# A change to a kernel

A Trainium2 kernel in Tile for eight cores. Each change is traced through the code before it is run; then its result is given, and at the end why.

## The inputs

From the reference program:

~~~python
D_MODEL = 1024
BATCH = 1
SEQ = 256
DEPTH = 2
N_MEM = 256
EPS = 1e-6
DA_HEADS = 8
DA_HEAD_DIM = 64
DA_V_DIM = 2 * DA_HEAD_DIM
DA_WIDTH = DA_HEADS * DA_V_DIM
DA_QK_COLS = DA_HEADS * 2 * DA_HEAD_DIM
DA_LAMBDA_STD = 0.1
Q_BLOCK = 128
SSM_EXPAND = 2
SSM_INNER = SSM_EXPAND * D_MODEL
SSM_HEAD_DIM = 64
SSM_HEADS = SSM_INNER // SSM_HEAD_DIM
SSM_GROUPS = 4
SSM_STATE = 128
SSM_CONV = 5
SSM_CHUNK = 128
SSM_BC_COLS = SSM_GROUPS * SSM_STATE
SSM_CONV_CH = SSM_INNER + 2 * SSM_BC_COLS
SSM_DT_COLS = 2 * SSM_HEADS
DT_MIN = 0.001
DT_MAX = 0.1
XA_HEADS = 4
XA_HEAD_DIM = D_MODEL // XA_HEADS
XA_WIDTH = XA_HEADS * XA_HEAD_DIM
N_BRANCH = 3
GATE_COLS = N_BRANCH * D_MODEL
IN_SIZES = (DA_QK_COLS, DA_QK_COLS, DA_WIDTH, SSM_INNER, SSM_CONV_CH, SSM_DT_COLS, XA_WIDTH, GATE_COLS)
IN_COLS = sum(IN_SIZES)
BRANCH_IN = DA_WIDTH + SSM_INNER + XA_WIDTH
FFN_HIDDEN = -(-8 * D_MODEL // (3 * 256)) * 256
kernel_name = "hybrid_diffattn_bimamba2_memxattn_encoder"
~~~

The reference program's inputs, by name, type and shape, before any split over the cores:

~~~text
x: bfloat16 [1, 256, 1024]
mem: bfloat16 [1, 256, 1024]
mix_norm_g: bfloat16 [2, 1024]
w_in: bfloat16 [2, 1024, 12352]
da_lambda_q1: bfloat16 [2, 64]
da_lambda_k1: bfloat16 [2, 64]
da_lambda_q2: bfloat16 [2, 64]
da_lambda_k2: bfloat16 [2, 64]
da_subln_g: bfloat16 [2, 128]
ssm_conv_w: bfloat16 [2, 5, 3072]
ssm_conv_b: bfloat16 [2, 3072]
ssm_dt_bias: bfloat16 [2, 2, 32]
ssm_A_log: bfloat16 [2, 2, 32]
ssm_D: bfloat16 [2, 32]
ssm_norm_g: bfloat16 [2, 2048]
mem_norm_g: bfloat16 [2, 1024]
w_mem_kv: bfloat16 [2, 1024, 2048]
w_branch: bfloat16 [2, 4096, 1024]
w_out: bfloat16 [2, 1024, 1024]
ffn_norm_g: bfloat16 [2, 1024]
w_ffn_in: bfloat16 [2, 1024, 5632]
w_ffn_out: bfloat16 [2, 2816, 1024]
final_norm_g: bfloat16 [1024]
~~~

## The kernel

This version passes the check below. Parts that the changes do not touch are left out, as marked.

~~~python
import math
import random
import numpy as np
import ml_dtypes
from contextlib import ExitStack
import concourse.bass as bass
from concourse import mybir
BF = mybir.dt.bfloat16
F32 = mybir.dt.float32
FR = mybir.dt.float32r
AF = mybir.ActivationFunctionType
ALU = mybir.AluOpType
AX = mybir.AxisListType.X
P = 128
T = 256
D = 1024
KC = 8
# ... lines 18 to 22 left out
HL = HID // 8
HT = (128, 128, 96)
# ... lines 25 to 29 left out
    one = np.ones((P, P))
# ... lines 31 to 36 left out
class Plan:
    def __init__(self, banks=8):
        self.ops, self.banks = {}, banks
    def add(self, name, eng, dur, deps, fn, alloc=None, free=(), at=0.0, tail=0.0):
        assert name not in self.ops, name
        self.ops[name] = dict(eng=eng, dur=dur, deps=tuple(deps), fn=fn, alloc=alloc, free=tuple(free), at=at, tail=tail)
    def schedule(self, prio, lat):
# ... lines 44 to 46 left out
        while left:
            best = None
            for n in left:
# ... lines 50 to 53 left out
                for d in o["deps"]:
                    t = done.get(d)
                    if t is None:
# ... lines 57 to 61 left out
                else:
                    st = max(rdy, free_at.get(o["eng"], 0.0))
                    key = (round(st, 3), -prio[n])
                    if best is None or key < best[0]:
                        best = (key, n, st)
            if best is None:
# ... lines 68 to 74 left out
            order.append(n)
        return end, order
    def run(self, lat=0.15, tries=400):
        ops = self.ops
        succ = {n: [] for n in ops}
        for n, o in ops.items():
            for d in o["deps"]:
                succ[d].append(n)
# ... lines 83 to 90 left out
        names = sorted(ops)
# ... lines 92 to 101 left out
def kernel(tc, ins, outs):
    nc = tc.nc
    G = [list(range(8))]
    V, S, Q, TE = nc.vector, nc.scalar, nc.gpsimd, nc.tensor
# ... lines 106 to 114 left out
    with (
        tc.sbuf_pool(name="cst", bufs=1) as cp,
        tc.sbuf_pool(name="wts", bufs=1) as wp,
        tc.sbuf_pool(name="rcv", bufs=1) as rp,
        tc.sbuf_pool(name="wrk", bufs=1) as sp,
        tc.psum_pool(name="psum", bufs=8) as pp_,
        nc.allow_non_contiguous_dma(reason="small parameter loads"),
    ):
        def mm(shape=(P, 512), dt=F32, name="ps"):
            return pp_.tile(list(shape), dt, name=name, tag="ps")
        pjt = ddt = sct = mm
# ... lines 126 to 129 left out
        S.dma_start(out=cst[:], in_=ctab_d[:, :])
        ident, UFw, UBw = cst[:, 0:P], cst[:, P:3 * P], cst[:, 2 * P:4 * P]
        LE, ONE, GE = cst[:, P:2 * P], cst[:, 2 * P:3 * P], cst[:, 3 * P:4 * P]
        prA = cp.tile([8, P], BF, name="prA")
        S.dma_start(out=prA[:], in_=ins["mix_norm_g"][0].rearrange("(c p) -> c p", p=P))
# ... lines 135 to 141 left out
        gfin = cp.tile([P, P], BF, name="gfin")
# ... lines 143 to 151 left out
        def wslice(dst, src, o, n):
            return SY.dma_start(out=dst, in_=src[:, bass.ds(o, n)].rearrange("(k p) c -> p k c", p=P))
        WOFF = dict(v=(OV, 1), B=(OB, 0), C=(OC, 0), x=(OX, 2), q=(OQ, 1), k=(OK, 1), z=(OZ, 2), xq=(OXQ, 3))
        def ld_w(W, l, n):
            wi = ins["w_in"][l]
            if n == "vd":
                w = W[n] = wp.tile([P, KC, 136], BF, name="w_vd")
# ... lines 159 to 162 left out
            if n == "g":
                w = W[n] = wp.tile([P, KC, 384], BF, name="w_g")
# ... lines 165 to 168 left out
            w = W[n] = wp.tile([P, KC, c], BF, name="w_" + n)
            return [wslice(w[:], wi, o + base, c)]
        def ld_kv(l):
            kv = wp.tile([P, KC, 384], BF, name="w_kv")
# ... lines 173 to 175 left out
        def ld_wb(R, l):
            R["wb"] = wp.tile([P, 32, P], BF, name="w_b")
            return [SY.dma_start(out=R["wb"][:, 8 * i:8 * i + 8],
                                 in_=ins["w_branch"][l, 1024 * i:1024 * i + 1024, bass.ds(pid * P, P)].rearrange("(k p) c -> p k c", p=P))
                    for i in (0, 3, 1, 2)]
        def ld_of(R, l):
            R["wo"] = wp.tile([P, KC, P], BF, name="w_o")
            r = [wslice(R["wo"][:], ins["w_out"][l], pid * P, P)]
            R["fi"] = wp.tile([P, KC, 2, HL], BF, name="w_fi")
            for u in range(2):
                r.append(wslice(R["fi"][:, :, u], ins["w_ffn_in"][l], pid * HL + u * HID, HL))
            return r
        def ld_fo(R, l):
            R["fo"], r = [], []
            fo = ins["w_ffn_out"][l].rearrange("(c r) n -> r c n", c=8)
            for t in range(3):
                w = wp.tile([P, 8, P], BF, name=f"w_fo{t}")
                r.append(SY.dma_start(out=w[0:HT[t]], in_=fo[128 * t:128 * t + HT[t], :, bass.ds(pid * P, P)]))
                R["fo"].append(w)
            return r
        win, rest = {}, {}
        ld_w(win, 0, "vd")
        SY.dma_start(out=dtb[:], in_=ins["ssm_dt_bias"][:, :, bass.ds(pid * 4, 4)].rearrange("l d h -> (l d) h").unsqueeze(0).broadcast_to([P, 4, 4]))
        SY.dma_start(out=alg[:], in_=ins["ssm_A_log"][:, :, bass.ds(pid * 4, 4)].rearrange("l d h -> (l d) h").unsqueeze(0).broadcast_to([P, 4, 4]))
# ... lines 200 to 213 left out
        SY.dma_start(out=slp[:], in_=slope_d[bass.ds(pid, 1), :].broadcast_to([P, 1]))
        SY.dma_start(out=dist[:].rearrange("p a b -> p (a b)"), in_=dtab_d[:, :])
        ld_w(win, 0, "q")
        ld_w(win, 0, "k")
        SY.dma_start(out=dsr[:], in_=ins["ssm_D"][:, bass.ds(pid * 4, 4)].unsqueeze(0).broadcast_to([P, DEPTH, 4]))
        ld_w(win, 0, "z")
        for i, nm in enumerate(("da_lambda_q1", "da_lambda_k1", "da_lambda_q2", "da_lambda_k2")):
            SY.dma_start(out=lams[:, i], in_=ins[nm][:, :].unsqueeze(0).broadcast_to([P, DEPTH, 64]))
        ld_w(win, 0, "xq")
        ld_w(win, 0, "g")
        SY.dma_start(out=xow[:], in_=ins["x"][0][:, bass.ds(pid * P, P)].rearrange("(t p) d -> p t d", p=P))
        SY.dma_start(out=gfin[:], in_=ins["final_norm_g"][bass.ds(pid * P, P)].unsqueeze(0).broadcast_to([P, P]))
        ld_wb(rest, 0)
        ld_of(rest, 0)
        ld_fo(rest, 0)
        mhalf = cp.tile([P, 8], F32, name="mhalf")
        V.memset(mhalf[:], -0.5)
        onesf = cp.tile([P, P], F32, name="onesf")
        V.memset(onesf[:], 1.0)
        onesr = cp.tile([P, P], FR, name="onesr")
        V.tensor_copy(onesr[:], onesf[:])
        onesb = cp.tile([P, T], BF, name="onesb")
        V.memset(onesb[:], 1.0)
        wsrc = cp.tile([P, 512], BF, name="wsrc")
        Q.memset(wsrc[:], 0.0)
        cxs = [cp.tile([P, 2, T + 4], BF, name=f"cx{i}") for i in range(2)]
        for c in cxs:
            V.memset(c[:, :, 0:2], 0.0)
            V.memset(c[:, :, T + 2:T + 4], 0.0)
        dum = cp.tile([1, 2], F32, name="dum")
        V.memset(dum[:], 0.0)
        def preload(fn, src):
            S.activation(dum[0:1, 1:2], src, fn)
        preload(AF.Softplus, dum[0:1, 0:1])
        man = ExitStack()
        tc_man = man.enter_context(tc.manual_schedule(engines={mybir.EngineType.PE, mybir.EngineType.Pool, mybir.EngineType.DVE, mybir.EngineType.Activation}))
        def warm(n, N=256):
            ps = ddt()
            for _ in range(n):
                i = TE.matmul(ps[:, 0:N], lhsT=wsrc[:, 0:P], rhs=wsrc[:, 0:N], start=True, stop=True)
            return i
        def rsq(dst, src, n, N):
            t = sp.tile([P, 8], F32, name="rsqt", bufs=2)
            V.tensor_scalar(t[:, 0:n], src, 1.0 / N, EPS, op0=ALU.mult, op1=ALU.add)
            Q.tensor_tensor(dst, t[:, 0:n], mhalf[:, 0:n], op=ALU.pow)
# ... lines 259 to 266 stand in the diff
            return rb
        warm(20)
        ss0 = sp.tile([P, 2], F32, name="ss0")
        junk = sp.tile([P, D], BF, name="junk", tag="ED")
        xT = cp.tile([P, KC, T], BF, name="xT", tag="xT")
        xL = cp.tile([P, KC, T], BF, name="xL", tag="xL")
        mixgf = cp.tile([P, KC], F32, name="mixgf")
        r_tok = sp.tile([P, 2], F32, name="rtok", bufs=2)
        pxs = [pjt((P, 4, T), BF) for _ in range(2)]
        S.activation(junk[:], xin[:, 0], AF.Square, accum_out=ss0[:, 0:1])
        ps = mm((P, 40), BF)
        TE.transpose(ps[:, 0:8], prA[:], ident[0:8, 0:8])
        V.tensor_copy(mixgf[:], ps[:, 0:8])
        for hf in range(2):
            for t in range(2):
                for c in range(4):
                    TE.transpose(pxs[hf][:, c, t * P:(t + 1) * P], xin[:, t, (4 * hf + c) * P:(4 * hf + c + 1) * P], ident)
        S.activation(junk[:], xin[:, 1], AF.Square, accum_out=ss0[:, 1:2])
        for c in range(KC):
            if c in (1, 4, 6):
                S.activation(xT[:, c], pxs[c // 4][:, c % 4], AF.Copy, scale=mixgf[:, c:c + 1])
            else:
                if c == 3:
                    rsq(r_tok[:], ss0[:], 2, D)
                V.tensor_scalar(xT[:, c], pxs[c // 4][:, c % 4], mixgf[:, c:c + 1], None, op0=ALU.mult)
        Abc = cp.tile([P, DEPTH, 8], F32, name="Abc")
        cwT = cp.tile([P, 4, DEPTH, 5], BF, name="cwT")
        cbT = cp.tile([P, 4, DEPTH], BF, name="cbT")
        cwF = cp.tile([P, 48], F32, name="cwF")
        gtlt = cp.tile([P, 2, P], BF, name="gtlt")
        msk = cp.tile([P, 384], BF, name="msk")
        MFk, MBk = msk[:, 0:T], msk[:, P:3 * P]
        pcl = cp.tile([P, 26], F32, name="pcl")
        cdg = [cp.tile([P, 4, 6, P], BF, name=f"cdiag{l}", tag="xT" if l else "cdiag") for l in range(1)]
        def mask_prep():
            V.tensor_tensor(gtlt[:, 0], ONE, LE, op=ALU.subtract)
            V.tensor_tensor(gtlt[:, 1], ONE, GE, op=ALU.subtract)
            V.tensor_scalar(msk[:], cst[:, P:4 * P], 0.0625, None, op0=ALU.mult)
        def conv_diag1(t):
            for k in range(5):
                i = V.tensor_scalar(cdg[1][:, t, k], ident, cwF[:, 10 * t + 5 + k:10 * t + 6 + k], None, op0=ALU.mult)
            V.tensor_scalar(cdg[1][:, t, 5], ident, cwF[:, 41 + 2 * t:42 + 2 * t], None, op0=ALU.mult)
            return i
# ... lines 310 to 314 left out
        xloc = cp.tile([P, T], F32, name="xloc")
        xsrc = [xT[:, k] for k in range(KC)]
        xlo = [xL[:, k] for k in range(KC)]
# ... lines 318 to 322 left out
        def lam_prep():
# ... lines 324 to 326 left out
            V.tensor_reduce(lsum[:], lprod[:], axis=AX, op=ALU.add)
        def lam_fin():
            V.tensor_tensor(lam[:], lsum[:, 0], lsum[:, 1], op=ALU.subtract)
            for l in range(DEPTH):
                V.tensor_scalar(lam[:, l:l + 1], lam[:, l:l + 1], linit[l], None, op0=ALU.add)
# ... lines 332 to 335 left out
            dv = dsr[:].rearrange("p l (j h) -> p l j h", h=2)
            for hf in range(2):
                V.tensor_scalar(dskq[64 * hf:64 * hf + 64], dv[64 * hf:64 * hf + 64, :, :, hf], 0.25, None, op0=ALU.mult)
        def x_own():
            ps = mm((P, T), BF)
            for t in range(2):
                TE.transpose(ps[:, t * P:(t + 1) * P], xow[:, t], ident)
            V.tensor_copy(xloc[:], ps[:])
        memT = cp.tile([P, KC, T], BF, name="memT")
        rm = cp.tile([P, 2], F32, name="rm")
        rbm = []
        def mem_gl(l, mg, ml, c):
            V.tensor_scalar(mg[:, c], memT[:, c], memg(l, c), None, op0=ALU.mult)
            if ml is not None:
                V.scalar_tensor_tensor(ml[:, c], memT[:, c], memg(l, c), mg[:, c], op0=ALU.mult, op1=ALU.subtract)
        KT = [cp.tile([P, 2, T], FR, name=f"KxT{l}") for l in range(DEPTH)]
        VX = [cp.tile([P, 2, P], BF, name=f"Vx{l}") for l in range(DEPTH)]
        pkv = {}
        def mem_k(l, kv, mg, ml, j):
            ps = pkv["k", j] = mm()
            ms = [m for m in (mg, ml) if m is not None]
            for i, m in enumerate(ms):
                for k in range(KC):
                    TE.matmul(ps[:, 0:T], lhsT=kv[:, k, j * P:(j + 1) * P], rhs=m[:, k], start=i + k == 0, stop=i == len(ms) - 1 and k == KC - 1)
        def mem_ke(l, j):
            return V.tensor_tensor(KT[l][:, j], pkv["k", j][:, 0:T], rbm[0][:], op=ALU.mult)
        def mem_v(l, kv, mg):
            ps = pkv["v"] = mm()
            for t in range(2):
                for k in range(KC):
                    TE.matmul(ps[:, t * P:(t + 1) * P], lhsT=mg[:, k, t * P:(t + 1) * P], rhs=kv[:, k, 256:384], start=k == 0, stop=k == KC - 1)
        def mem_ve(l):
            for t in range(2):
                S.activation(VX[l][:, t], pkv["v"][:, t * P:(t + 1) * P], AF.Copy, scale=rm[:, t:t + 1])
        for l in range(DEPTH):
            e_xa = rp.tile([P, 8, T], BF, name="e_xa")
            e_da = rp.tile([P, 8, T], BF, name="e_da")
            e_sm = [rp.tile([P, 8, T], BF, name=f"e_sm{j}") for j in range(2)]
            e_ss = [rp.tile([P, 8, 2], F32, name=f"e_ss{i}") for i in range(3)]
            e_m = rp.tile([P, 8, T], BF, name="e_m")
            e_x1 = rp.tile([P, 8, T], BF, name="e_x1")
            e_a = [rp.tile([P, 8, T], BF, name=f"e_a{t}") for t in range(3)]
            e_x2 = rp.tile([P, 8, T], BF, name=f"e_x2{l}")
# ... lines 379 to 389 stand in the diff
                def proj_into(o, w, c0, fine=False):
                    srcs = xsrc + xlo if fine else xsrc
                    for i, xx in enumerate(srcs):
                        TE.matmul(o, lhsT=w[:, i % KC, c0:c0 + P], rhs=xx[:, 0:T], start=i == 0, stop=i == len(srcs) - 1)
                rh = sp.tile([P, 2], F32, name="rh", bufs=2)
                r16 = sp.tile([P, 2], F32, name="r16", bufs=2)
                vt = sp.tile([P, 2, P], BF, name="vt")
                dtr = sp.tile([P, 2, 8], F32, name="dtr")
                dtf = sp.tile([P, 2, 8], F32, name="dtf")
                dts = sp.tile([P, 2, 8], BF, name="dts")
                av = sp.tile([P, 2, 8], BF, name="av")
                L_ = [sp.tile([P, 2, 4, P], BF, name=f"L{t}", tag=f"L{t}") for t in range(2)]
                cv = [sp.tile([P, 2, T], BF, name=f"cv{i}") for i in range(2)]
                cvx, cvb = cv
                qT = sp.tile([P, T], FR, name="qT")
                kT = sp.tile([P, T], FR, name="kT")
                ED = sp.tile([P, 2, 4, T], BF, name="ED")
                sz = [sp.tile([P, T], BF, name=f"sz{j}") for j in range(2)]
                cbF = [sp.tile([P, T], BF, name=f"cbF{t}") for t in range(2)]
                cbB = [sp.tile([P, T], BF, name=f"cbB{t}") for t in range(2)]
                xd = sp.tile([P, 2, 2, 4, 64], BF, name="xd")
                msm = [sp.tile([P, T], BF, name=f"msm{j}") for j in range(2)]
                sqs = [sp.tile([P, T], BF, name=f"sq{j}") for j in range(2)]
                mss = sp.tile([P, 2], F32, name="mss")
                gth = sp.tile([P, 2, 384], BF, name="gth")
                jk2 = sp.tile([P, P], BF, name="jk2")
                qx = sp.tile([P, 2, T], FR, name="qx")
                X = {}
                plan = Plan()
                O = plan.add
                at = (lambda t: max(0.0, t - 16.0)) if l == 0 else (lambda t: 0.0)
                w1 = (lambda t: 0.0) if l == 0 else (lambda t: t)
                fine = l == 0
                MMC, H = 0.131, 0.066
                dg = sp.tile([P, 2, P], FR, name="diag")
                rbc = sp.tile([P, T], F32, name="rbc", bufs=2)
                def f_diag():
                    for t in range(2):
                        V.tensor_scalar(dg[:, t], ident, r_tok[:, t:t + 1], None, op0=ALU.mult)
                def f_rbm():
                    X["r"] = mm()
                    TE.matmul(X["r"][:, 0:T], lhsT=onesr[:], rhs=dg[:].rearrange("p a b -> p (a b)"), start=True, stop=True)
# ... lines 432 to 436 left out
                O("rbc", "S", 0.27, ["rmm"], lambda: S.copy(rbc[:], X["r"][:, 0:T]), free=["r"])
                O("rsc", "V", 0.14, [], f_rsc, at=w1(1.6))
                rb2 = rbc[:].unsqueeze(1).broadcast_to([P, 2, T])
                def f_vd():
                    ps = X["vd"] = mm((P, 2, 136))
                    for t in range(2):
                        for k in range(KC):
                            TE.matmul(ps[:, t], lhsT=xsrc[k][:, t * P:(t + 1) * P], rhs=win["vd"][:, k], start=k == 0, stop=k == KC - 1)
                def f_dtr():
                    for t in range(2):
                        V.scalar_tensor_tensor(dtr[:, t], X["vd"][:, t, 128:136], r_tok[:, t:t + 1], dtb[:, 2 * l:2 * l + 2].rearrange("p a b -> p (a b)"), op0=ALU.mult, op1=ALU.add)
                def f_av():
                    V.tensor_tensor(av[:], dtf[:], Abc[:, l].unsqueeze(1).broadcast_to([P, 2, 8]), op=ALU.mult)
                    V.tensor_copy(dts[:], dtf[:])
                def f_vt():
                    for t in range(2):
                        S.activation(vt[:, t], X["vd"][:, t, 0:P], AF.Copy, scale=r_tok[:, t:t + 1])
# ... lines 454 to 459 left out
                if l == 0:
                    O("abe", "S", 0.11, ["pexp"], lambda: S.activation(Abc[:], alg[:].rearrange("p (l d) h -> p l (d h)", d=2), AF.Exp))
                    O("abn", "V", 0.08, ["abe"], lambda: V.tensor_scalar(Abc[:], Abc[:], -1.0, None, op0=ALU.mult))
                    avd.append("abn")
                O("av", "V", 0.16, avd, f_av)
                if l == 0:
                    def f_prb():
                        X["prb"] = mm((P, 48), BF)
                        TE.transpose(X["prb"][:], prB[:], ident[0:48, 0:48])
# ... lines 469 to 472 left out
                    def f_cd(t):
                        def f():
                            Q.tensor_tensor(cdg[0][:, t, 0:5], ident.unsqueeze(1).broadcast_to([P, 5, P]), cwT[:, t, 0].unsqueeze(2).broadcast_to([P, 5, P]), op=ALU.mult)
                            V.tensor_scalar(cdg[0][:, t, 5], ident, cwF[:, 40 + 2 * t:41 + 2 * t], None, op0=ALU.mult)
# ... lines 477 to 482 left out
                    def f_prc():
                        X["prc"] = mm((P, 26), BF)
                        TE.transpose(X["prc"][:], prC[:], ident[0:26, 0:26])
# ... lines 486 to 493 left out
                    def f_xl(c):
                        return lambda: V.scalar_tensor_tensor(xL[:, c], pxs[c // 4][:, c % 4], mixgf[:, c:c + 1], xT[:, c], op0=ALU.mult, op1=ALU.subtract)
                    for c in range(KC):
                        O(f"xl{c}", "V", 0.4, [], f_xl(c), at=1.0, free=["x"] if c % 4 == 3 else [])
                    def f_msq():
                        ssm = X["ssm"] = sp.tile([P, 2], F32, name="ssm")
                        for t in range(2):
                            S.activation(junk[:], mem[:, t], AF.Square, accum_out=ssm[:, t:t + 1])
                    def f_rmd():
                        for t in range(2):
                            V.tensor_scalar(X["mdg"][:, t], ident, rm[:, t:t + 1], None, op0=ALU.mult)
                    def f_rmm():
                        X["rm"] = mm()
                        TE.matmul(X["rm"][:, 0:T], lhsT=onesr[:], rhs=X["mdg"][:].rearrange("p a b -> p (a b)"), start=True, stop=True)
                    def f_mt(hf):
                        def f():
                            ps = X["mt", hf] = mm((P, 4, T), BF)
                            for c in range(4):
                                for t in range(2):
                                    TE.transpose(ps[:, c, t * P:(t + 1) * P], mem[:, t, (4 * hf + c) * P:(4 * hf + c + 1) * P], ident)
# ... lines 514 to 521 left out
                    rbm.append(rbmt)
                    O("rbm", "S", 0.27, ["rmm2"], lambda: S.copy(rbmt[:], X["rm"][:, 0:T]), free=["rm"])
                    mg = sp.tile([P, KC, T], BF, name="memTg")
                    ml = sp.tile([P, KC, T], BF, name="memTl", tag="ML")
                    for hf in range(2):
                        O(f"mt{hf}", "T", 8 * H, [], f_mt(hf), alloc=1, at=at(24.0))
                        O(f"mte{hf}", "S", 0.9, [f"mt{hf}"], (lambda hf: lambda: S.copy(memT[:, 4 * hf:4 * hf + 4], X["mt", hf][:]))(hf), free=["mt"])
                    for c in range(KC):
                        O(f"mgl{c}", "V", 0.6, [f"mte{c // 4}", "prce"] + (["mt1"] if c == 0 else []), (lambda c: lambda: mem_gl(0, mg, ml, c))(c))
                    for jj in range(2):
                        O(f"mk{jj}", "T", 16 * MMC, [f"mgl{c}" for c in range(KC)], (lambda jj: lambda: mem_k(0, kvw, mg, ml, jj))(jj), alloc=1, at=at(26.8))
                        O(f"mke{jj}", "V", 0.34, [f"mk{jj}", "rbm"], (lambda jj: lambda: mem_ke(0, jj))(jj), free=["k"])
                    O("mv", "T", 16 * H, [f"mgl{c}" for c in range(KC)], lambda: mem_v(0, kvw, mg), alloc=1, at=at(28.3))
                    O("mve", "S", 0.5, ["mv", "rmp"], lambda: mem_ve(0), free=["v"])
                def f_L(t, d):
                    return lambda: Q.tensor_tensor(L_[t][:, d], gtlt[:, d].unsqueeze(1).broadcast_to([P, 4, P]), av[:, t, 4 * d:4 * d + 4].unsqueeze(2).broadcast_to([P, 4, P]), op=ALU.mult)
# ... lines 538 to 540 left out
                def f_pp(pi, jj, n, c0):
                    def f():
                        if jj == 0:
                            X["pp", pi] = mm((P, 2, T))
                        proj_into(X["pp", pi][:, jj], win[n], c0)
                    return f
                def f_cv(pi):
                    def f():
                        pc = X["pc", pi] = mm((P, 2, T))
# ... lines 550 to 553 left out
                def f_cvt(pi):
                    def f():
                        X["th", pi] = sp.tile([P, 2, T], BF, name="cth", bufs=2)
                        S.activation(X["th", pi][:], X["pc", pi][:], AF.Tanh, scale=0.5)
                    return f
                for pi, nm, a0, a1 in ((1, (("B", 0), ("C", 0)), 19.3, 20.8), (0, (("x", 0), ("x", P)), 22.4, 22.4)):
                    O(f"pa{pi}", "T", 8 * MMC, [], f_pp(pi, 0, *nm[0]), alloc=1, at=at(a0))
                    O(f"pb{pi}", "T", 8 * MMC, [f"pa{pi}"], f_pp(pi, 1, *nm[1]), at=at(a1))
                    O(f"cx{pi}", "V", 0.6, [f"pb{pi}", "rbc"], (lambda pi: lambda: V.tensor_tensor(cxs[pi][:, :, 2:T + 2], X["pp", pi][:], rb2, op=ALU.mult))(pi), free=["pp"])
                    O(f"cv{pi}", "T", 12 * MMC, [f"cx{pi}"] + ([f"cd{2 * pi}", f"cd{2 * pi + 1}"] if l == 0 else []), f_cv(pi), alloc=1)
                    O(f"ct{pi}", "S", 0.48, [f"cv{pi}", "pexp"], f_cvt(pi))
                    O(f"cy{pi}", "V", 0.6, [f"ct{pi}"], (lambda pi: lambda: V.scalar_tensor_tensor(cv[pi][:], X["th", pi][:], 1.0, X["pc", pi][:], op0=ALU.add, op1=ALU.mult))(pi), free=["pc"])
                def f_dd(t, hp):
                    def f():
                        ps = X["dd", t, hp] = mm((P, 2, T))
# ... lines 569 to 583 left out
                def f_cb():
                    ps = X["cb"] = mm((P, 2, T))
# ... lines 586 to 597 left out
                def f_xd():
                    ps = X["xd"] = mm((P, 2, 4, 64), BF)
                    for t in range(2):
                        for j in range(2):
                            TE.transpose(ps[:, t, 2 * j:2 * j + 2].rearrange("p a b -> p (a b)"), cvx[:, j, t * P:(t + 1) * P], ident)
                def f_xdf():
                    for t in range(2):
                        V.tensor_tensor(xd[:, t, 0], X["xd"][:, t], dts[:, t, 0:4].unsqueeze(2).broadcast_to([P, 4, 64]), op=ALU.mult)
                def f_xdb():
                    for t in range(2):
                        Q.tensor_tensor(xd[:, t, 1], xtk[:, t], dts[:, t, 4:8].unsqueeze(2).broadcast_to([P, 4, 64]), op=ALU.mult)
                O("xd", "T", 0.27, ["cy0"], f_xd, alloc=1)
                O("xdc", "S", 0.48, ["xd"], lambda: S.copy(xtk[:], X["xd"][:]))
                O("xdf", "V", 0.67, ["xd", "av"], f_xdf)
                O("xdb", "Q", 1.14, ["xdc", "av", "xdf"], f_xdb, free=["xd"])
                def f_M(t):
                    def f():
# ... lines 615 to 618 left out
                        V.tensor_tensor(X["MF"][t][:], ED[:, t, :, a:b], cbF[t][:, a:b].unsqueeze(1).broadcast_to([P, 4, b - a]), op=ALU.mult)
                        a, b = ((0, P), (0, T))[t]
                        V.tensor_tensor(X["MB"][t][:], ED[:, t, :, a:b], cbB[t][:, a:b].unsqueeze(1).broadcast_to([P, 4, b - a]), op=ALU.mult)
# ... lines 622 to 624 left out
                def f_z(jj):
                    def f():
                        if jj == 0:
                            X["z"] = mm((P, 2, T))
                        proj_into(X["z"][:, jj], win["z"], jj * P)
                    return f
                zz = [sp.tile([P, T], BF, name=f"zz{j}") for j in range(2)]
                zt = [sp.tile([P, T], BF, name="zth", bufs=2) for j in range(2)]
                O("z0", "T", 8 * MMC, [], f_z(0), alloc=1, at=at(33.2))
                O("z1", "T", 8 * MMC, ["z0"], f_z(1))
                for j in range(2):
                    O(f"zz{j}", "V", 0.34, ["z1", "rbc"], (lambda j: lambda: V.tensor_tensor(zz[j][:], X["z"][:, j], rbc[:], op=ALU.mult))(j), free=["z"] if j else [])
                    O(f"zt{j}", "S", 0.31, [f"zz{j}", "pexp"], (lambda j: lambda: S.activation(zt[j][:], zz[j][:], AF.Tanh, scale=0.5))(j))
                    O(f"sz{j}", "V", 0.34, [f"zt{j}"], (lambda j: lambda: V.scalar_tensor_tensor(sz[j][:], zt[j][:], 1.0, zz[j][:], op0=ALU.add, op1=ALU.mult))(j))
                yt = [sp.tile([P, T], BF, name="yt", bufs=2) for j in range(2)]
                yg = [sp.tile([P, T], BF, name="yg", bufs=2) for j in range(2)]
                def f_y(j):
                    def f():
                        MF, MB = X["MF"], X["MB"]
                        ps = X["y", j] = mm()
# ... lines 645 to 652 left out
                def f_yt(j):
                    def f():
                        V.scalar_tensor_tensor(yt[j][:], cvx[:, j], dskq[:, l, j:j + 1], X["y", j][:, 0:T], op0=ALU.mult, op1=ALU.add)
                        V.tensor_tensor(yg[j][:], yt[j][:], sz[j][:], op=ALU.mult)
                    return f
                def f_ms(j):
                    def f():
                        V.tensor_scalar(msm[j][:], yg[j][:], sngf(l, j), None, op0=ALU.mult)
                        bcast(e_sm[j], msm[j])
                    return f
                for j in range(2):
                    O(f"y{j}", "T", 0.9, ["M0", "M1", "xdb", "xdf"], f_y(j), alloc=1)
                    O(f"yt{j}", "V", 0.6, [f"y{j}", f"sz{j}"] + (["dsk"] if l == 0 else []), f_yt(j), free=["y"])
                    O(f"ysq{j}", "S", 0.31, [f"yt{j}"], (lambda j: lambda: S.activation(sqs[j][:], yg[j][:], AF.Square))(j))
                    O(f"yms{j}", "V", 0.2, [f"yt{j}"] + (["prce"] if l == 0 else []), f_ms(j), tail=5.5 - j)
                def f_mss():
                    ps = X["mss"] = mm()
# ... lines 670 to 677 left out
                def f_qk(jj, n):
                    def f():
                        if jj == 0:
                            X["qk"] = mm((P, 2, T))
                        proj_into(X["qk"][:, jj], win[n], 0, fine)
                    return f
                xls = [f"xl{c}" for c in range(KC)] if fine else []
# ... lines 685 to 692 left out
                att = sp.tile([P, 2, T], BF, name="at")
# ... lines 694 to 698 left out
                def f_sc(c):
                    def f():
                        ps = X["sc", c] = mm((P, 2, T))
                        TE.matmul(ps[:].rearrange("p a b -> p (a b)"), lhsT=ident, rhs=nbias[:].rearrange("p a b -> p (a b)"), start=True, stop=False)
# ... lines 703 to 705 left out
                def f_ex(c):
                    def f():
                        for qt in range(2):
                            S.activation(pr[:, c, qt], X["sc", c][:, qt], AF.Exp, bias=nmx[:, c, qt:qt + 1], accum_out=ssum[:, c, qt:qt + 1])
# ... lines 710 to 716 left out
                def f_p1(qt):
                    return lambda: S.activation(pr[:, 1, qt], pr[:, 1, qt], AF.Copy, scale=rs[:, 1, qt:qt + 1])
                def f_at(qt):
                    return lambda: V.scalar_tensor_tensor(att[:, qt], pr[:, 0, qt], rs[:, 0, qt:qt + 1], pr[:, 1, qt], op0=ALU.mult, op1=ALU.subtract)
                def f_tr(key, src):
                    def f():
                        pt = X[key] = mm((P, 2, T), BF)
                        for qt in range(2):
                            for kt in range(2):
                                TE.transpose(pt[:, kt, qt * P:(qt + 1) * P], src[:, qt, kt * P:(kt + 1) * P], ident)
                    return f
                def f_pv():
                    po = X["po"] = mm((P, 2, P))
# ... lines 730 to 732 left out
                def f_osq():
                    for qt in range(2):
                        S.activation(jk2[:], X["po"][:, qt], AF.Square, accum_out=sso[:, qt:qt + 1])
                def f_ot():
                    X["pt2"] = mm((P, T), BF)
                    for qt in range(2):
                        TE.transpose(X["pt2"][:, qt * P:(qt + 1) * P], on[:, qt], ident)
                def f_mda():
                    S.activation(mda[:], X["pt2"][:], AF.Copy, scale=slgs[:, l:l + 1])
                    bcast(e_da, mda)
                for c in range(2):
                    O(f"sc{c}", "T", 0.8, ["qe", "ke"] + (["nbias"] if l == 0 else []), f_sc(c), alloc=1)
                    O(f"mx{c}", "V", 0.6, [f"sc{c}"], (lambda c: lambda: V.tensor_reduce(nmx[:, c], X["sc", c][:], axis=AX, op=ALU.max, negate=True))(c))
# ... lines 746 to 751 left out
                O("aT", "S", 0.48, ["dat"], lambda: S.copy(aT[:], X["dat"][:]), free=["dat"])
# ... lines 753 to 757 left out
                O("on1", "S", 0.25, ["orp"], lambda: S.activation(on[:, 1], X["po"][:, 1], AF.Copy, scale=ro[:, 1:2]))
                O("ot", "T", 0.14, ["on0", "on1"], f_ot, alloc=1, free=["po"])
                O("mda", "S", 0.36, ["ot"] + (["slg"] if l == 0 else []), f_mda, free=["pt2"], tail=4.0)
                def f_xq(jj):
                    def f():
                        if jj == 0:
                            X["xq"] = mm((P, 2, T))
                        proj_into(X["xq"][:, jj], win["xq"], jj * P, fine)
# ... lines 766 to 773 left out
                def f_xs():
                    sx = X["sx"] = mm((P, 2, T))
# ... lines 776 to 780 left out
                    V.tensor_tensor(nmx2[:], nmx2[:], r16[:], op=ALU.mult)
                def f_xe():
                    for qt in range(2):
                        S.activation(px[:, qt], X["sx"][:, qt], AF.Exp, bias=nmx2[:, qt:qt + 1], scale=r16[:, qt:qt + 1], accum_out=ssx[:, qt:qt + 1])
                def f_xp():
                    V.reciprocal(rsx[:], ssx[:])
                    for qt in range(2):
                        V.tensor_scalar(pxb[:, qt], px[:, qt], rsx[:, qt:qt + 1], None, op0=ALU.mult)
                def f_xv():
                    ps = X["xv"] = mm()
                    for kt in range(2):
                        TE.matmul(ps[:, 0:T], lhsT=VX[l][:, kt], rhs=pxT[:, kt], start=kt == 0, stop=kt == 1)
                def f_mxa():
                    X["i_xa"] = S.copy(mxa[:], X["xv"][:, 0:T])
                    bcast(e_xa, mxa)
                O("xq0", "T", (16 if fine else 8) * MMC, xls, f_xq(0), alloc=1, at=at(35.6))
                O("xq1", "T", (16 if fine else 8) * MMC, ["xq0"], f_xq(1))
                O("xqe", "V", 0.6, ["xq1"], lambda: V.tensor_copy(qx[:], X["xq"][:]), free=["xq"])
                O("xs", "T", 0.6, ["xqe"] + (["mke0", "mke1"] if l == 0 else []), f_xs, alloc=1)
                O("xm", "V", 0.67, ["xs", "rsc"], f_xm)
                O("xe", "S", 1.1, ["xm", "pexp"], f_xe, free=["sx"])
                O("xp", "V", 0.62, ["xe"], f_xp)
                O("xt", "T", 0.27, ["xp"], f_tr("xt", pxb), alloc=1)
                O("xte", "S", 0.48, ["xt"], lambda: S.copy(pxT[:], X["xt"][:]), free=["xt"])
                O("xv", "T", 0.27, ["xte"] + (["mve"] if l == 0 else []), f_xv, alloc=1)
                O("mxa", "S", 0.27, ["xv"], f_mxa, free=["xv"], tail=4.0)
                def f_g(t):
                    def f():
                        ps = X["g", t] = mm()
                        for k in range(KC):
                            TE.matmul(ps[:, 0:384], lhsT=xsrc[k][:, t * P:(t + 1) * P], rhs=win["g"][:, k], start=k == 0, stop=k == KC - 1)
                    return f
                for t in range(2):
                    O(f"g{t}", "T", 1.6, [], f_g(t), alloc=1, at=at(39.8))
                    O(f"ge{t}", "S", 0.47, [f"g{t}", "rsc", "pexp"], (lambda t: lambda: S.activation(gth[:, t], X["g", t][:, 0:384], AF.Tanh, scale=rh[:, t:t + 1]))(t), free=["g"])
                plan.live0 = 2 if l == 0 else 0
                plan.run()
                if not last:
                    win = {}
                    mg1 = sp.tile([P, KC, T], BF, name="memTg")
                    for c in range(KC):
                        i = S.activation(mg1[:, c], memT[:, c], AF.Copy, scale=memg(1, c))
                        if c == 2:
# ... lines 824 to 840 stand in the diff
                rg = sp.tile([P, 4, 2], F32, name="rg")
                rsq(rg[:].rearrange("p g t -> p (g t)"), ssg[:].rearrange("p g t -> p (g t)"), 8, 512)
                gs = sp.tile([P, 2, 4, P], BF, name="gs", tag="xd")
                dgr = sp.tile([P, 2, 4, P], BF, name="dgr", tag="px")
# ... lines 845 to 873 stand in the diff
                if l == 0:
                    x_own()
                    mem_k(1, kvw, mg1, None, 0)
                    mem_k(1, kvw, mg1, None, 1)
                    gated(ld_w(win, 1, "vd"), mem_ke(1, 0))
                    mem_ke(1, 1)
                    cdg.append(cp.tile([P, 4, 6, P], BF, name="cdiag1", tag="xT"))
                    conv_diag1(2)
                    warm(3)
                else:
                    warm(14)
                def r_of(dss):
                    st = sp.tile([P, 2], F32, name="sst")
                    V.tensor_reduce(st[:], dss[:].rearrange("p c t -> p t c"), axis=AX, op=ALU.add)
                    r = sp.tile([P, 2], F32, name="rtok", bufs=2)
                    rsq(r[:], st[:], 2, D)
                    return r
                def finish_x(ps, gcol, dst, dss):
                    xg = sp.tile([P, T], F32, name="xg")
                    V.tensor_scalar(xg[:], xloc[:], gcol, None, op0=ALU.mult)
                    msg = sp.tile([P, T], BF, name="xmsg")
                    V.scalar_tensor_tensor(msg[:], ps, gcol, xg[:], op0=ALU.mult, op1=ALU.add)
                    bcast(dst, msg)
                    V.tensor_tensor(xloc[:], xloc[:], ps, op=ALU.add)
                    warm(6)
                    sq = sp.tile([P, T], BF, name="xsq")
                    S.activation(sq[:], xloc[:], AF.Square)
                    p2 = mm()
                    for t in range(2):
                        TE.matmul(p2[:, t:t + 1], lhsT=sq[:, t * P:(t + 1) * P], rhs=onesb[:, 0:1], start=True, stop=True)
                    mxs = sp.tile([P, 2], F32, name="mxs", bufs=2)
                    i = V.tensor_copy(mxs[:], p2[:, 0:2])
                    bcast(dss, mxs)
                    return (lambda: r_of(dss)), i
                ps = ddt()
                for c in range(8):
                    TE.matmul(ps[:, 0:T], lhsT=rest["wo"][:, c], rhs=e_m[:, c], start=c == 0, stop=c == 7)
                r1, i_x1 = finish_x(ps[:, 0:T], fgo(l), e_x1, e_ss[1])
# ... lines 912 to 921 stand in the diff
                    mem_ve(1)
                    i = conv_diag1(3)
                    warm(2)
# ... lines 925 to 948 stand in the diff
                    conv_diag1(1)
                    for n in ("q", "k"):
                        gated(ld_w(win, 1, n), i)
                    psd = ddt()
                    for t in range(3):
                        n = HT[t]
                        for c in range(8):
                            TE.matmul(psd[:, 0:T], lhsT=rest["fo"][t][0:n, c], rhs=e_a[t][0:n, c], start=t == 0 and c == 0, stop=t == 2 and c == 7)
                    r_tok, i_x2 = finish_x(psd[:, 0:T], mgo1, e_x2, e_ss[2])
                    i = warm(4)
                    warm(10)
                    rest = {}
                    for n in ("z", "xq", "g"):
                        gated(ld_w(win, 1, n), i)
                    gated(ld_wb(rest, 1) + ld_of(rest, 1) + ld_fo(rest, 1), i)
                    r_tok = r_tok()
                    xsrc = [e_x2[:, k] for k in range(KC)]
# ... lines 966 to 983 stand in the diff
        man.close()
        ot = sp.tile([P, 2, 8, P], BF, name="ot", tag="memTg")
        for i, (t, h) in enumerate(((0, 0), (0, 1), (1, 0), (1, 1))):
            c = slice(4 * h, 4 * h + 4)
            if i < 3:
                V.tensor_scalar(ot[:, t, c], e_x2[:, c, t * P:(t + 1) * P], r_tok[:, t:t + 1], None, op0=ALU.mult)
            else:
                S.activation(ot[:, t, c], e_x2[:, c, t * P:(t + 1) * P], AF.Copy, scale=r_tok[:, t:t + 1])
            (SY, S)[i == 3].dma_start(out=outs[0][0, t * P:(t + 1) * P, 512 * h:512 * h + 512], in_=ot[:, t, c].rearrange("p c d -> p (c d)"))
~~~

## The check

Each version is built for the chip and then run in the instruction-level simulator with its race detector on. The run must end, and the outputs must be finite and agree with the reference within bounds. A version can fail by a data race, a semaphore race, a deadlock, NaN or inf, wrong values, a read of memory that it has not written, or a refusal by the build. The simulator fills memory that was never written with NaN and refuses most reads of bytes that still belong to an earlier tile. Tile gives a tile its slot at its first write; tiles of one tag take their slots in the order in which the code first writes them, while other ready work may be reordered; a deadlock over slots is found when the kernel is built.

## Change 1, to the kernel above

~~~diff
--- before.py
+++ after.py
@@ -259,8 +259,8 @@
         def rbc_of(r, pool=None, nm="rbc"):
             ps = mm()
             dg = sp.tile([P, 2, P], FR, name="diag")
-            for t in range(2):
-                V.tensor_scalar(dg[:, t], ident, r[:, t:t + 1], None, op0=ALU.mult)
+            V.tensor_scalar(dg[:, 0], ident, r[:, 0:1], None, op0=ALU.mult)
+            S.activation(dg[:, 1], ident, AF.Copy, scale=r[:, 1:2])
             TE.matmul(ps[:, 0:T], lhsT=onesr[:], rhs=dg[:].rearrange("p a b -> p (a b)"), start=True, stop=True)
             rb = (pool or sp).tile([P, T], F32, name=nm, bufs=1 if pool else 2)
             S.copy(rb[:], ps[:, 0:T])
@@ -379,11 +379,13 @@
             last = l == DEPTH - 1
             with tc.collective(replica_groups=G, shared_outs=[e_ss[0][:], e_ss[1][:], e_ss[2][:], e_xa[:], e_da[:], e_sm[0][:], e_sm[1][:], e_m[:], e_x1[:], e_a[0][:], e_a[1][:], e_a[2][:], e_x2[:]], sems=13) as cc:
                 si = [0]
+                sent = []
                 def bcast(dst, src, np_=P):
                     s = cc.sems[si[0]]
                     inc = cc.remote_dma_broadcast_einops(dst[0:np_], src[0:np_], remote_sem=s, repeat="R p f -> S p R f")
                     cc.wait_inc(s, inc, acquire=[dst[:]])
                     si[0] += 1
+                    sent.append(dst)
                 def gated(dmas, op):
                     for d in dmas:
                         after(d, op)
@@ -824,17 +826,16 @@
                             kvw, d = ld_kv(1)
                             gated(d, i)
                 wb = rest["wb"]
-                mxx = cp.tile([P, 2, 2, P], F32, name="mxx", tag="xL")
-                xlT, xf = mxx[:, 0], mxx[:, 1]
                 mxb = sp.tile([P, 2, 2, P], BF, name="mxb", tag="MF1")
                 m0, m1 = mxb[:, 0], mxb[:, 1]
                 acc = [sct((P, 4, P)) for t in range(2)]
-                for j in range(2):
+                js = sorted(range(2), key=lambda j: [d is e_sm[j] for d in sent].index(True))
+                for jj, j in enumerate(js):
                     for t in range(2):
                         for g in range(4):
                             for o in range(2):
                                 c = 2 * g + o
-                                TE.matmul(acc[t][:, g], lhsT=e_sm[j][:, c, t * P:(t + 1) * P], rhs=wb[:, 8 + 2 * c + j], start=j + o + g == 0, stop=j + o + g == 5)
+                                TE.matmul(acc[t][:, g], lhsT=e_sm[j][:, c, t * P:(t + 1) * P], rhs=wb[:, 8 + 2 * c + j], start=jj + o + g == 0, stop=jj + o + g == 5)
                 ssv = e_ss[0][:]
                 ssg = sp.tile([P, 4, 2], F32, name="ssg")
                 V.tensor_tensor(ssg[:], ssv.rearrange("p (g o) t -> p g o t", o=2)[:, :, 0], ssv.rearrange("p (g o) t -> p g o t", o=2)[:, :, 1], op=ALU.add)
@@ -845,29 +846,37 @@
                 pmT = mm((P, T))
                 for t in range(2):
                     V.scalar_tensor_tensor(gs[:, t], gth[:, t, P:2 * P].unsqueeze(1).broadcast_to([P, 4, P]), 1.0, acc[t][:], op0=ALU.add, op1=ALU.mult)
+                bs = [(0, e_da, 0, m0, 0), (1, e_xa, 24, m1, 256)]
+                bs.sort(key=lambda x: [d is x[1] for d in sent].index(True))
                 pb = {}
-                def products(b, e, k0):
-                    ps = pb[b] = mm((P, 2, P))
-                    for t in range(2):
-                        for c in range(8):
-                            TE.matmul(ps[:, t], lhsT=e[:, c, t * P:(t + 1) * P], rhs=wb[:, k0 + c], start=c == 0, stop=c == 7)
-                def gate(b, m, g0):
-                    V.scalar_tensor_tensor(m, gth[:, :, g0:g0 + P], 1.0, pb[b][:], op0=ALU.add, op1=ALU.mult)
-                def merge(b, m, last_):
-                    for t in range(2):
-                        TE.matmul(pmT[:, t * P:(t + 1) * P], lhsT=m[:, t], rhs=ident, start=b + t == 0, stop=last_ and t == 1)
-                products(0, e_da, 0)
+                def products(i, t):
+                    b, e, k0, m, g0 = bs[i]
+                    if t == 0:
+                        pb[i] = mm((P, 2, P))
+                    for c in range(8):
+                        TE.matmul(pb[i][:, t], lhsT=e[:, c, t * P:(t + 1) * P], rhs=wb[:, k0 + c], start=c == 0, stop=c == 7)
+                def gate(i):
+                    b, e, k0, m, g0 = bs[i]
+                    V.scalar_tensor_tensor(m, gth[:, :, g0:g0 + P], 1.0, pb[i][:], op0=ALU.add, op1=ALU.mult)
+                def merge(i):
+                    for t in range(2):
+                        TE.matmul(pmT[:, t * P:(t + 1) * P], lhsT=bs[i][3][:, t], rhs=ident, start=i + t == 0, stop=i + t == 2)
+                def diag_mm(t):
+                    for g in range(4):
+                        TE.matmul(pmT[:, t * P:(t + 1) * P], lhsT=gs[:, t, g], rhs=dgr[:, t, g], start=False, stop=False)
+                for t in range(2):
+                    products(0, t)
+                gate(0)
                 for g in range(4):
                     V.tensor_scalar(dgr[:, 0, g], ident, rg[:, g, 0:1], None, op0=ALU.mult)
                     S.activation(dgr[:, 1, g], ident, AF.Copy, scale=rg[:, g, 1:2])
-                gate(0, m0, 0)
-                products(1, e_xa, 24)
-                merge(0, m0, False)
-                gate(1, m1, 256)
+                merge(0)
+                diag_mm(0)
                 for t in range(2):
-                    for g in range(4):
-                        TE.matmul(pmT[:, t * P:(t + 1) * P], lhsT=gs[:, t, g], rhs=dgr[:, t, g], start=False, stop=False)
-                merge(1, m1, True)
+                    products(1, t)
+                gate(1)
+                diag_mm(1)
+                merge(1)
                 mmt = sp.tile([P, T], BF, name="mmt")
                 i_m = S.activation(mmt[:], pmT[:], AF.Copy, scale=0.5)
                 bcast(e_m, mmt)
@@ -912,10 +921,9 @@
                 if last:
                     identf = cp.tile([P, P], F32, name="identf")
                     V.tensor_copy(identf[:], ident)
-                    ps = mm((P, 2, P))
-                    for t in range(2):
-                        TE.transpose(ps[:, t], xloc[:, t * P:(t + 1) * P], identf[:])
-                    S.copy(xlT, ps[:])
+                    psd = ddt((P, 2, P))
+                    for t in range(2):
+                        TE.matmul(psd[:, t], lhsT=xloc[:, t * P:(t + 1) * P], rhs=identf[:], start=t == 0, stop=False)
                     warm(3)
                 else:
                     mem_v(1, kvw, mg1)
@@ -925,24 +933,38 @@
                     for n in ("B", "x", "C"):
                         gated(ld_w(win, 1, n), i)
                 fi = rest["fi"]
-                for t in range(3):
+                pf = {}
+                def ffn_mm(u, t):
                     n = HT[t]
-                    pp = pjt((P, 2, T))
-                    for u in range(2):
-                        for k in range(KC):
-                            TE.matmul(pp[0:n, u], lhsT=fi[:, k, u, 128 * t:128 * t + n], rhs=e_x1[:, k, 0:T], start=k == 0, stop=k == KC - 1)
-                            if (t, u, k) == (0, 1, 3):
-                                rb1 = rbc_of(r1())
+                    pf[u, t] = pjt()
+                    for k in range(KC):
+                        TE.matmul(pf[u, t][0:n, 0:T], lhsT=fi[:, k, u, 128 * t:128 * t + n], rhs=e_x1[:, k, 0:T], start=k == 0, stop=k == KC - 1)
+                        if (u, t, k) == (0, 1, 3):
+                            pf["r"] = rbc_of(r1())
+                def ffn_gate(t):
+                    n = HT[t]
                     gr = sp.tile([P, T], BF, name="fgr", tag="yt", bufs=2)
-                    V.tensor_tensor(gr[0:n], pp[0:n, 0], rb1[0:n], op=ALU.mult)
+                    V.tensor_tensor(gr[0:n], pf[0, t][0:n, 0:T], pf["r"][0:n], op=ALU.mult)
                     th = sp.tile([P, T], BF, name="fth", tag="zth", bufs=2)
                     S.activation(th[0:n], gr[0:n], AF.Tanh, scale=0.5)
-                    ur = sp.tile([P, T], BF, name="fur", tag="yg", bufs=2)
-                    V.scalar_tensor_tensor(ur[0:n], pp[0:n, 1], 0.5, rb1[0:n], op0=ALU.mult, op1=ALU.mult)
-                    V.tensor_tensor(ur[0:n], ur[0:n], gr[0:n], op=ALU.mult)
+                    V.scalar_tensor_tensor(gr[0:n], gr[0:n], 0.5, pf["r"][0:n], op0=ALU.mult, op1=ALU.mult)
+                    sg = pf["s", t] = sp.tile([P, T], BF, name="fur", tag="yg", bufs=2)
+                    V.scalar_tensor_tensor(sg[0:n], th[0:n], 1.0, gr[0:n], op0=ALU.add, op1=ALU.mult)
+                    return th
+                def ffn_up(t):
+                    n = HT[t]
                     ac = sp.tile([P, T], BF, name=f"act{t}")
-                    i_a = V.scalar_tensor_tensor(ac[0:n], th[0:n], 1.0, ur[0:n], op0=ALU.add, op1=ALU.mult)
+                    i = V.tensor_tensor(ac[0:n], pf[1, t][0:n, 0:T], pf["s", t][0:n], op=ALU.mult)
                     bcast(e_a[t], ac, n)
+                    return i
+                for u, t in ((0, 0), (0, 1), (1, 0), (0, 2), (1, 1), (1, 2)):
+                    ffn_mm(u, t)
+                ffn_gate(0)
+                ffn_up(0)
+                ffn_gate(1)
+                ffn_up(1)
+                th = ffn_gate(2)
+                i_a = ffn_up(2)
                 if not last:
                     preload(AF.Softplus, th[0:1, 0:1])
                     i = conv_diag1(0)
@@ -966,18 +988,17 @@
                     xlo = []
                 else:
                     warm(12)
-                    psd = ddt((P, 2, P))
                     for t in range(3):
                         n = HT[t]
                         for tt in range(2):
                             for c in range(8):
-                                TE.matmul(psd[:, tt], lhsT=e_a[t][0:n, c, tt * P:(tt + 1) * P], rhs=rest["fo"][t][0:n, c], start=t + c + tt == 0, stop=t + c + tt == 10)
+                                TE.matmul(psd[:, tt], lhsT=e_a[t][0:n, c, tt * P:(tt + 1) * P], rhs=rest["fo"][t][0:n, c], start=False, stop=t + c + tt == 10)
+                    xf = psd
                     mxs = sp.tile([P, 2], F32, name="mxs", bufs=2)
                     msg = sp.tile([P, T], BF, name="xmsg")
-                    V.tensor_tensor(xf, psd[:], xlT, op=ALU.add)
                     S.activation(jk2[:], xf[:, 0], AF.Square, accum_out=mxs[:, 0:1])
                     V.scalar_tensor_tensor(msg[:, 0:P], xf[:, 1], 1.0, xf[:, 1], op0=ALU.mult, op1=ALU.mult, accum_out=mxs[:, 1:2])
-                    V.tensor_tensor(msg[:].rearrange("p (t c) -> p t c", t=2), xf, gfin[:].unsqueeze(1).broadcast_to([P, 2, P]), op=ALU.mult)
+                    V.tensor_tensor(msg[:].rearrange("p (t c) -> p t c", t=2), xf[:], gfin[:].unsqueeze(1).broadcast_to([P, 2, P]), op=ALU.mult)
                     bcast(e_ss[2], mxs)
                     bcast(e_x2, msg)
                     r_tok = r_of(e_ss[2])
~~~

### Trace

1. Hunks in order.
 - `rbc_of`: `dg[:, 1]` moves from V to S.
 - `sent` list in `bcast`; semaphore indices unchanged.
 - `mxx` (tag "xL") removed; the `acc` loops follow arrival order with `jj`.
 - Branch products become `products(i, t)`, `gate(i)`, `merge(i)`, `diag_mm(t)`; banks `pb`, `pmT`; `dgr` writes unchanged.
 - Last layer: `psd` is opened early and takes xloc transposed through a matmul.
 - FFN: six `pf` banks instead of three `pp`; tags "yt", "zth", "yg" reused.
 - Tail: `psd` accumulates with `start=False`; `xf = psd`, so the statistics read PSUM.

2. `rbc_of`. Is `S.activation(dg[:, 1], ident, AF.Copy, scale=r[:, 1:2])` legal? Input is bf16 SBUF, output an FR SBUF tile, scale a [P,1] fp32 operand. V writes half 0, S half 1, and the matmul reads both; Tile orders both writers before it. S then runs `S.copy(rb[:], ps...)`, which needs that matmul, and its diagonal write stands earlier on S. No cycle.

3. `sent`. Does `.index(True)` always find its item? `f_ms(j)` calls `bcast(e_sm[j], ...)`, `f_mda` sends `e_da`, `f_mxa` sends `e_xa`, all inside `plan.run()` before the sort. The test is by identity on the same objects, and the list is new for each layer. It resolves. The calls still fit thirteen semaphores: three e_ss, e_xa, e_da, two e_sm, e_m, e_x1, three e_a, e_x2.

4. `acc`. One tile of 4*128*4 = 2048 bytes is one bank. First trip jj=0, g=0, o=0 has start, clearing the bank bits; g=1 then overwrites where bits are clear. A middle trip such as jj=1, g=0, o=0 adds. Last trip jj=1, g=3, o=1 sums to 5 and stops. The weight index still uses the true `j`, so swapped order changes only summation order.

5. Merge. `merge(0)` with t=0 starts (i+t=0) and clears pmT's bank; t=1 overwrites columns 128-255 because their bits are clear. `diag_mm(0)`, `diag_mm(1)` and `merge(1)` add; i+t=2 occurs only at the last matmul. In `pb[i]`, t=1's start clears the bits of finished t=0 columns but not the data, by the Trainium skill's PSUM page. On V, `gate(0)` stands before the `dgr` writes and waits only on `products(0, ...)`, which precede `merge(0)` on PE. Both dgr halves are written before `diag_mm` needs them. No circular wait appears.

6. Early `psd`. Is the seed right? It is 2*128*4 = 1024 bytes, one bank. t=0 has start=True; t=1 has start=False and lands on cleared bits. Each computes xloc-slice transposed times identity, both operands fp32, giving token rows and channel columns, matching the later `e_a` products. Those use start=False and add where the bits are set. The first write on every column precedes them in PE order, and the seed was made by PE, so the skill's warning about engine-written seeds does not apply.

7. PSUM slots. After `psd` come a warm tile, pf(0,0), pf(0,1), the rbc tile, pf(1,0), pf(0,2), pf(1,1) and pf(1,2). That is nine with psd against eight banks. The warm tile has no reader beyond its own matmuls, and the rbc tile frees after `S.copy`. Both releases need nothing from a later pf, so seven long-lived tiles (psd and six pf) fit. Slots come from a free pool, so psd keeping one does not block a rotation. At l=0 there is no psd across this stretch.

8. FFN names and tags. `pf["r"]` is set at (0,1,3), before any `ffn_gate`. `gr` is rewritten in place after tanh has read it; Tile orders that overwrite. The value is pf1·(th+1)·0.5·g·r, algebraically the old product. Third `gr`, `th` and `sg` with bufs=2 reuse the first slots, whose last readers sit earlier on V. `th` is returned for the preload. n=96 bounds every access for t=2.

9. Tail statistics. Formerly `V.tensor_tensor(xf, psd[:], xlT, op=ALU.add)` put xf in SBUF. That line is gone and `xf = psd`. S reads `xf[:, 0]` alone from PSUM, which is legal. The next is `V.scalar_tensor_tensor(msg[:, 0:P], xf[:, 1], 1.0, xf[:, 1], op0=ALU.mult, op1=ALU.mult, accum_out=mxs[:, 1:2])`. Are both tensor inputs in PSUM? Yes: in0 and in1 are the same psd slice. The skill's PSUM page allows a VectorE instruction one PSUM tensor input; with two, the second reads as zeros and no error is raised. The scalar 1.0 does not change the count.

10. Consequence. The product is xf·0, so `mxs[:, 1]` is 0 on every core. `bcast(e_ss[2], mxs)` sends it, `r_of` sums eight zeros, and `rsq` gives (0/1024 + 1e-6)^-0.5 = 1000 for tokens 128-255. The output for t=1 is `e_x2` times 1000, finite and far too large; t=0 is right. EPS keeps it from inf. By contrast the other V reads hold one PSUM input each: `gate` pairs gth with pb, `ffn_up` pairs pf with sg, and the following msg multiply pairs psd with gfin.

11. Is there a race around that line? S and V both read psd's bank, a collision if simultaneous; Tile serializes two engines on one bank within a tensor. The junk in `msg[:, 0:P]` is overwritten on V before `bcast(e_x2, msg)`.

12. Weighing. Order, slots, accumulation flags and sends all hold on the printed lines. One fault remains, certain on every schedule: two PSUM tensor inputs on one VectorE instruction. The rule describes a silent zero rather than a refusal, so wrong values in the second half of the tokens are expected; a builder check refusing the operand is the lesser possibility.

Verdict before the run: it gives wrong values (chance of passing: 27 in 100).

### Result

The version was refused by the build.

~~~text
AssertionError: scalar_tensor_tensor: in0 and in1 cannot both be in PSUM; an instruction reads at most one non-scalar input from PSUM (copy one to SBUF first)
~~~

## Trying a fix

Step 9 found this fault: the message's in0 and in1 are both `xf[:, 1]`, and `xf = psd` made them PSUM. The refusal precedes the zero sum of step 10. A repair needs one PSUM input; `AF.Square` on S takes one and needs no copy.

~~~diff
--- before.py
+++ after.py
@@ -998,5 +998,5 @@
                     msg = sp.tile([P, T], BF, name="xmsg")
                     S.activation(jk2[:], xf[:, 0], AF.Square, accum_out=mxs[:, 0:1])
-                    V.scalar_tensor_tensor(msg[:, 0:P], xf[:, 1], 1.0, xf[:, 1], op0=ALU.mult, op1=ALU.mult, accum_out=mxs[:, 1:2])
+                    S.activation(jk2[:], xf[:, 1], AF.Square, accum_out=mxs[:, 1:2])
                     V.tensor_tensor(msg[:].rearrange("p (t c) -> p t c", t=2), xf[:], gfin[:].unsqueeze(1).broadcast_to([P, 2, P]), op=ALU.mult)
                     bcast(e_ss[2], mxs)
~~~

Both statistics now use the form that `f_osq` already uses: one PSUM input, `jk2` rewritten in order on S, separate columns of `mxs`. `msg` is first written by the gfin multiply, whose other input is SBUF. No tile is added, and the peak stays at eight banks, with psd, six pf tiles and one short-lived tile. The refusal may have hidden a fault in the early fp32 seed or the reordered branches, but the printed flags and orders hold. Chance of passing: 85 in 100.

The patched version passed the check.

The pass confirms that the operand pair was the fault that stopped the build, and that the seed, branch order and banks pass together; it proves none of them alone, and the patched version was not run on a chip. The patch cures the fault. It gives up the split of the two squares between S and V. Copying `xf[:, 1]` to SBUF before the product on V was another way.

## Why change 1 failed

A VectorE instruction may take at most one tensor input from PSUM. The build's message states this for `scalar_tensor_tensor`, and the PSUM page of the Trainium skill gives the same limit. Reading one slice twice does not lift it. Before change 1 the same instruction was legal, because `xf` was `mxx[:, 1]`, an SBUF tile of `cp` that the dropped add had filled.

On a chip. The build refuses this version, so no program exists and nothing reaches a chip.

The trace in hindsight. Step 9 found the right line and the right rule; steps 10 and 12 drew the wrong outcome. Step 10 ran the arithmetic on to `mxs[:, 1]` being 0 and a factor of 1000, which presupposes a built program. Step 12 then said "The rule describes a silent zero rather than a refusal" and called a builder check "the lesser possibility". What was assumed is that a rule describing what the chip does with such an instruction also tells what the builder lets through. Both operands are known at the call, `xf[:, 1]` twice on a tile of `pp_`, so an operand rule can be tested while the instruction is made, and the check names a refusal by the build as a failure of its own. That pointed to a refusal by the build.

The counts elsewhere hold: thirteen sends, and seven long-lived banks with nine tiles in all. The patched version passed, so the check found no second fault behind the refusal.

To carry over. When a change turns an SBUF intermediate into an alias of its PSUM accumulator, recheck every VectorE instruction that reads it for two PSUM tensor inputs, a square written as x times x included. The build refuses such a pair in `scalar_tensor_tensor`. For another operand rule whose operands are known while the instruction is made, weigh a build refusal before computing any values.
